# A change to a kernel

A Trainium2 kernel in Tile. Each change is traced through the code before it is run; then its result is given, and at the end why.

## The inputs

From the reference program:

~~~python
D_MODEL = 1024
BATCH = 1
SEQ = 256
DEPTH = 2
GRID_W = 64
CTX_LEN = 256
N_MIXERS = 2
N_LRU_LAYERS = (DEPTH + N_MIXERS - 1) // N_MIXERS
N_ATTN_LAYERS = DEPTH // N_MIXERS
D_RNN = D_MODEL
N_LRU_BLOCKS = 8
LRU_BLOCK = D_RNN // N_LRU_BLOCKS
CONV_W = 4
LRU_C = 8.0
HEAD_DIM = 64
N_HEADS = D_MODEL // HEAD_DIM
N_KV_HEADS = 4
KV_GROUP = N_HEADS // N_KV_HEADS
ROPE_THETA = 10000.0
Q_BLOCK = 128
N_EXPERTS = 16
N_EXPERT_GROUPS = 4
EXPERTS_PER_GROUP = N_EXPERTS // N_EXPERT_GROUPS
TOP_K = 2
EXPERT_FF = 512
N_MOD = 6
EPS = 1e-6
kernel_name = "hybrid_rglru_gqa_grouped_moe_dit"
~~~

The reference program's inputs, by name, type and shape:

~~~text
x: float32 [1, 256, 1024]
c: float32 [1, 1024]
ctx: float32 [1, 256, 1024]
c_ctx: float32 [1024]
ada_w: float32 [2, 1024, 6144]
ada_b: float32 [2, 6144]
norm_mix_w: float32 [2, 1024]
norm_ffn_w: float32 [2, 1024]
lru_in_w: float32 [1, 1024, 2048]
lru_conv_w: float32 [1, 4, 1024]
lru_conv_b: float32 [1, 1024]
lru_gate_a_w: float32 [1, 2, 8, 128, 128]
lru_gate_a_b: float32 [1, 2, 1024]
lru_gate_x_w: float32 [1, 2, 8, 128, 128]
lru_gate_x_b: float32 [1, 2, 1024]
lru_lambda: float32 [1, 2, 1024]
lru_out_w: float32 [1, 1024, 1024]
attn_qkv_w: float32 [1, 1024, 1536]
attn_q_norm_w: float32 [1, 64]
attn_k_norm_w: float32 [1, 64]
attn_o_w: float32 [1, 1024, 1024]
router_w: float32 [1024, 16]
router_b: float32 [16]
moe_w1: float32 [2, 16, 1024, 512]
moe_w3: float32 [2, 16, 1024, 512]
moe_w2: float32 [2, 16, 512, 1024]
~~~

## The kernel

This version passes the check below. Parts that the changes do not touch are left out, as marked.

~~~python
from contextlib import ExitStack
import concourse.bass as bass
import concourse.tile as tile
from concourse import mybir
from concourse._compat import with_exitstack
F32 = mybir.dt.float32
BF16 = mybir.dt.bfloat16
I32 = mybir.dt.int32
AF = mybir.ActivationFunctionType
ALU = mybir.AluOpType
AX = mybir.AxisListType
ET = mybir.EngineType
D = 1024
NK = 8
E = 16
FF = 512
EPS = 1e-6
NW = 7
FAR = 8192
FILL0, FILL1, FILL2 = range(0, 4), range(4, 10), range(10, 12)
C_ID, C_LT, C_IO, C_D2, C_D4 = 0, 128, 256, 512, 640
C_COS, C_SIN = 768, 896
C_LM = 1024
C_P = 1040
C_J = 1041
C_CG = 1044
C_N = 1108
@with_exitstack
def hybrid_kernel(ctx: ExitStack, tc: tile.TileContext, x, c, ctxt, c_ctx, ada_w, ada_b, norm_mix_w, norm_ffn_w,
# ... lines 30 to 33 left out
    PSUM = bass.MemoryType.PSUM
    cp = ctx.enter_context(tc.tile_pool(name="const", bufs=1))
    wp = ctx.enter_context(tc.tile_pool(name="weights", bufs=NW))
    ps = ctx.enter_context(tc.tile_pool(name="psum", bufs=8, space=PSUM))
    dp = ctx.enter_context(tc.tile_pool(name="dram", bufs=1, space=bass.MemoryType.DRAM))
    def bank(name="bank"):
        return ps.tile([128, 512], F32, tag="bank", name=name)
    def show(name, ap):
        if dbg is not None and name in dbg:
            nc.gpsimd.dma_start(dbg[name], ap)
    jobs = []
    live = {}
    state = {"sent": 0}
    counts, wanted = {}, {}
    def kview(w, n0, n1):
        return w[:, n0:n1].rearrange("(k p) f -> p k f", p=128)
    def add_job(key, parts):
        jobs.append((key, parts))
    def send():
# ... lines 53 to 56 left out
        t = wp.tile([128, 4096], F32, tag="w", name="w")
# ... lines 58 to 63 left out
        for lo, hi, src in parts:
# ... lines 65 to 69 left out
        live[key] = t
    def take(key):
        return live[key]
    def done(key):
        live.pop(key)
        send()
    def ada_job(i, n):
        add_job(("ada", i, n), [(0, 4096, kview(ada_w[i], n * 512, n * 512 + 512))])
# ... lines 78 to 92 left out
    def moe_jobs(i):
        for e in range(E):
            add_job(("w1", i, e), [(0, 4096, kview(moe_w1[i][e], 0, FF))])
            add_job(("w3", i, e), [(0, 4096, kview(moe_w3[i][e], 0, FF))])
            add_job(("w2", i, e), [(0, 4096, moe_w2[i][e].rearrange("(k p) f -> p k f", p=128))])
# ... lines 98 to 109 left out
    cst = cp.tile([128, C_N], F32, name="cst")
    nc.scalar.dma_start(cst, cf)
    ident = cst[:, C_ID:C_ID + 128]
    init = ExitStack()
    ip = init.enter_context(tc.tile_pool(name="init", bufs=1))
    crow = ip.tile([16, 128], F32, name="crow")
    nc.scalar.dma_start(crow[0:8, :], c_ctx.rearrange("(k p) -> k p", p=128))
    nc.scalar.dma_start(crow[8:16, :], c[0].rearrange("(k p) -> k p", p=128))
    xr = cp.tile([128, 4, D], F32, name="xr")
# ... lines 119 to 122 left out
    v1 = ip.tile([128, 128], F32, name="v1")
    v2 = ip.tile([128, 128], F32, name="v2")
    nc.gpsimd.memset(v2, 0.0)
    def rows(t, at, src):
        n = src.shape[0]
        nc.scalar.dma_start(t[at:at + n, :], src)
# ... lines 129 to 136 left out
    rw = cp.tile([128, NK, E], F32, name="rw")
    nc.scalar.dma_start(rw, router_w.rearrange("(k p) e -> p k e", p=128))
    rb = cp.tile([128, E], F32, name="rb")
    nc.scalar.dma_start(rb, router_b.unsqueeze(0).to_broadcast([128, E]))
    qkw = cp.tile([128, 2, 64], F32, name="qkw")
    nc.scalar.dma_start(qkw[:, 0, :], attn_q_norm_w.to_broadcast([128, 64]))
    nc.scalar.dma_start(qkw[:, 1, :], attn_k_norm_w.to_broadcast([128, 64]))
    eps = cp.tile([128, 1], F32, name="eps")
# ... lines 145 to 147 left out
    st = cp.tile([128, NK, 32], F32, name="st")
# ... lines 149 to 154 left out
    vt = cp.tile([128, 256], F32, name="vt")
# ... lines 156 to 160 left out
    lt_b = cp.tile([128, 128], BF16, name="lt_b")
    nc.vector.tensor_copy(lt_b, cst[:, C_LT:C_LT + 128])
    io_b = cp.tile([128, 256], BF16, name="io_b")
    nc.vector.tensor_copy(io_b, cst[:, C_IO:C_IO + 256])
    dup_b = cp.tile([128, 256], BF16, name="dup_b")
    nc.vector.tensor_copy(dup_b, cst[:, C_D2:C_D2 + 256])
    ones_b = cp.tile([128, 128], BF16, name="ones_b")
    nc.vector.memset(ones_b, 1.0)
    adT = [cp.tile([128, 48, 2], F32, name=f"adT{i}") for i in range(2)]
    adx = ctx.enter_context(tc.tile_pool(name="adx", bufs=2))
    def ada(i, n):
        w = take(("ada", i, n)).rearrange("p (k f) -> p k f", k=NK)
        pa = bank()
        for r in range(2):
            for g in range(4):
                nc.tensor.matmul(pa[32 * g:32 * g + 32, :], st[:, 4 * r + g, :], w[:, 4 * r + g, :],
                                 start=r == 0, stop=r == 1, skip_group_check=True, tile_position=(0, 32 * g))
        done(("ada", i, n))
        ra = adx.tile([128, 512], F32, tag="ra", name="ra")
        nc.scalar.activation(ra, pa, AF.Copy)
        pb = bank()
        for q in range(4):
            nc.tensor.transpose(pb[:, q * 128:(q + 1) * 128], ra[:, q * 128:(q + 1) * 128], ident)
        rs = adx.tile([128, 4, 2], F32, tag="rs", name="rs")
        nc.vector.tensor_reduce(rs, pb.rearrange("p (q g j) -> p q j g", q=4, g=4)[:, :, 0:2, :], AX.X, ALU.add)
        nc.vector.tensor_add(adT[i][:, 4 * n:4 * n + 4, :], rs,
                             adab[:, i * 48 + 4 * n:i * 48 + 4 * n + 4].unsqueeze(2).to_broadcast([128, 4, 2]))
    SH_M, SC_M, G_M, SH_F, SC_F, G_F = range(6)
    def vec(i, m):
        return adT[i][:, m * 8:m * 8 + 8, :]
    def scale_vec(i, m, gain0, name):
        t = cp.tile([128, NK, 2], F32, name=name)
        g = vt[:, gain0 + i * 8:gain0 + i * 8 + 8].unsqueeze(2).to_broadcast([128, NK, 2])
        nc.vector.scalar_tensor_tensor(t, vec(i, m), 1.0, g, ALU.add, ALU.mult)
        return t
    def spread(dst, v, j):
        for h in range(2):
            pb = bank()
            for k in range(4):
                nc.tensor.matmul(pb[:, k * 128:(k + 1) * 128], v[:, 4 * h + k, j:j + 1].to_broadcast([128, 128]),
                                 ident, start=True, stop=True)
            nc.scalar.activation(dst[:, h * 512:(h + 1) * 512], pb, AF.Copy)
    def rstds(pool, srcs, junk):
        n = len(srcs)
        ss = pool.tile([128, 4], F32, tag="ss", name="ss")
        for a, s in enumerate(srcs):
            nc.scalar.activation(junk, s, AF.Square, accum_out=ss[:, a:a + 1])
        nc.scalar.activation(ss[:, 0:n], ss[:, 0:n], AF.Sqrt, bias=eps, scale=1.0 / D)
        rr = pool.tile([128, 4], F32, tag="rr", name="rr")
        nc.vector.reciprocal(rr[:, 0:n], ss[:, 0:n])
        return rr
    def mixer_in(pool, i, hT):
        junk = pool.tile([128, D], F32, tag="junk", name="junk", bufs=1)
        rr = rstds(pool, [xr[:, a, :] for a in range(4)], junk)
        A = scale_vec(i, SC_M, 96, f"am{i}")
        B = vec(i, SH_M)
        for j in range(2):
            xn = pool.tile([128, 2, D], F32, tag="xn", name="xn")
# ... lines 219 to 229 left out
    class Router:
        def __init__(self, i, chunks, pool):
            self.i, self.chunks, self.pool = i, chunks, pool
            C = len(chunks)
            self.conds = sorted({a // 2 for a in chunks})
            self.hr = dp.tile([128 * C, D], F32, name=f"hr{i}")
            self.yr = dp.tile([256 * C, D], F32, name=f"yr{i}")
            self.lg = cp.tile([128, C, E], F32, name=f"lg{i}")
            self.gm, self.ab, self.bb = {}, {}, {}
            for j in self.conds:
                self.gm[j] = pool.tile([128, D], F32, name=f"gm{j}", bufs=1)
                self.ab[j] = pool.tile([128, D], F32, name=f"ab{j}", bufs=1)
                self.bb[j] = pool.tile([128, D], F32, name=f"bb{j}", bufs=1)
        def spreads(self):
            A = scale_vec(self.i, SC_F, 112, f"af{self.i}")
            for j in self.conds:
                spread(self.gm[j], vec(self.i, G_M), j)
                spread(self.ab[j], A, j)
                spread(self.bb[j], vec(self.i, SH_F), j)
        def residual(self, n, half, pb):
            a = self.chunks[n]
            sl = slice(half * 512, half * 512 + 512)
            t = self.pool.tile([128, 512], F32, tag="rt", name="rt")
            nc.vector.tensor_mul(t, pb, self.gm[a // 2][:, sl])
            nc.vector.tensor_add(xr[:, a, sl], xr[:, a, sl], t)
        def norm(self, n):
            q, a = self.pool, self.chunks[n]
            ss = q.tile([128, 1], F32, tag="ss", name="ss")
            junk = q.tile([128, D], BF16, tag="junk", name="junk", bufs=1)
# ... lines 259 to 261 left out
            h = q.tile([128, D], F32, tag="h", name="h")
# ... lines 263 to 268 left out
        def turn(self, n):
            h = self.h
            self.hT = hT = self.pool.tile([128, D], F32, tag="hT", name="hT", bufs=1)
            for s in range(2):
                pb = bank()
                for k in range(4):
                    kk = 4 * s + k
                    nc.tensor.transpose(pb[:, k * 128:(k + 1) * 128], h[:, kk * 128:(kk + 1) * 128], ident)
                if s == 0:
                    nc.scalar.activation(hT[:, 0:512], pb, AF.Copy)
                else:
                    nc.vector.tensor_copy(hT[:, 512:1024], pb)
        def logits(self, n):
            pl = bank()
            for k in range(NK):
                nc.tensor.matmul(pl[:, 0:E], self.hT[:, k * 128:(k + 1) * 128], rw[:, k, :], start=k == 0, stop=k == NK - 1)
            nc.vector.tensor_add(self.lg[:, n, :], pl[:, 0:E], rb)
    def project_out(R, src, key):
        w = [take((key, s)).rearrange("p (k f) -> p k f", k=4) for s in range(2)]
        C = len(R.chunks)
        for n in range(C + 1):
            for half in range(2):
                if n < C:
                    pb = bank()
                    for k in range(NK):
                        nc.tensor.matmul(pb, src[:, k, n * 128:(n + 1) * 128], w[k // 4][:, k % 4, half * 512:half * 512 + 512],
                                         start=k == 0, stop=k == NK - 1)
                if n > 0:
                    (R.turn, R.logits)[half](n - 1)
                if n < C:
                    R.residual(n, half, pb)
            if n < C:
                R.norm(n)
            if n == C - 1:
                done((key, 0))
                done((key, 1))
    for n in range(4):
        ada(0, n)
    k8 = cp.tile([128, 16], F32, name="k8")
    k8n = cp.tile([128, 16], F32, name="k8n")
    k4 = cp.tile([128, 16], F32, name="k4")
    sw = cp.tile([128, 4, 16], F32, name="sw")
    def lambda_terms():
        nl, w, s, s2 = (sw[:, a, :] for a in range(4))
# ... lines 313 to 330 left out
    with tc.tile_pool(name="big0", bufs=1) as bp:
        hctx = ExitStack()
        hp = hctx.enter_context(tc.tile_pool(name="h0", bufs=1))
        hT = hp.tile([128, NK, 512], F32, name="hT")
        yT = bp.tile([128, NK, 512], F32, name="yT")
        with tc.tile_pool(name="n0", bufs=2) as n0:
            mixer_in(n0, 0, hT)
        show("hT0", hT)
        with tc.tile_pool(name="m0", bufs=1) as mp:
            upad = [mp.tile([128, 2, 260], F32, name=f"upad{a}") for a in range(2)]
            for a in range(2):
                nc.gpsimd.memset(upad[a], 0.0)
            def front(b):
# ... lines 344 to 352 left out
                uc = mp.tile([128, 512], F32, tag="uc", name="uc", bufs=2)
# ... lines 354 to 359 left out
            def gate_mm(b, uc):
                g = take("gates").rearrange("p (m d n e) -> p m d n e", m=2, d=2, n=8)
                r = {}
                for m in range(2):
                    for d in range(2):
                        pg = bank()
                        nc.tensor.matmul(pg, g[:, m, d, b, :], uc, start=True, stop=True)
                        t = mp.tile([128, 512], F32, tag=f"g{m}{d}", name=f"g{m}{d}")
# ... lines 368 to 373 left out
            def back(b, uc, r, pg):
                e = {}
                for d in range(2):
                    col = d * 8 + b
                    e[d] = mp.tile([128, 512], F32, tag=f"e{d}", name=f"e{d}")
                    nc.scalar.activation(e[d], r[0, d], AF.Exp, scale=k8n[:, col:col + 1])
                    nc.scalar.activation(r[0, d], r[0, d], AF.Tanh, scale=k4[:, col:col + 1])
                gl = mp.tile([128, 512], F32, tag="gl", name="gl")
# ... lines 382 to 385 left out
                for d in range(2):
# ... lines 387 to 389 left out
                    h = mp.tile([128, 512], F32, tag=f"h{d}", name=f"h{d}")
# ... lines 391 to 400 left out
            def gelu_mm(b):
                w = take(("ing", b // 4)).rearrange("p (k f) -> p k f", k=NK)
                cs = slice((b % 4) * 128, (b % 4) * 128 + 128)
                pg = bank()
                for k in range(NK):
                    nc.tensor.matmul(pg, w[:, k, cs], hT[:, k, :], start=k == 0, stop=k == NK - 1)
                if b % 4 == 3:
                    done(("ing", b // 4))
                return pg
# ... lines 410 to 422 left out
        with tc.tile_pool(name="o0", bufs=2) as op:
# ... lines 424 to 429 left out
    def moe(R, filler):
        with ExitStack() as ctx2:
            moe_(R, ctx2.enter_context(tc.tile_pool(name=f"route{R.i}", bufs=1)), filler)
    def moe_(R, rp, filler):
        i, chunks, conds, hr, yr, lg = R.i, R.chunks, R.conds, R.hr, R.yr, R.lg
        C = len(chunks)
        T = 128 * C
        gf = {j: rp.tile([128, D], F32, name=f"gf{j}") for j in conds}
        with tc.tile_pool(name=f"r{i}", bufs=1) as q:
            filler()
            for j in conds:
                spread(gf[j], vec(i, G_F), j)
            def small(shape, name, dt=F32):
                return q.tile(shape, dt, name=name, bufs=1)
# ... lines 444 to 490 left out
            cn = rp.tile([128, E], I32, name="cn")
# ... lines 492 to 495 left out
            ps1 = rp.tile([128, C * E], F32, name="ps1")
# ... lines 497 to 502 left out
            V = rp.tile([128, C, E, 6], BF16, name="V")
# ... lines 504 to 512 left out
        ps1v = ps1.rearrange("p (c e) -> p c e", c=C)
        work = ExitStack()
        wk = work.enter_context(tc.tile_pool(name=f"moe{i}", bufs=2))
        def lists(es, b0, nb, pool, tag):
            ne = len(es)
            pr = bank()
            for x, e in enumerate(es):
                ohs = []
                for n in range(C):
                    oh = wk.tile([128, 256], BF16, tag="oh", name="oh", bufs=C + 1)
                    if b0 == 0:
                        nc.vector.tensor_scalar(oh[:, 0:128 * nb], io_b[:, 0:128 * nb], ps1v[:, n, e:e + 1], None, ALU.is_equal)
                    else:
                        nc.vector.tensor_scalar(oh[:, 0:128 * nb], io_b[:, 0:128 * nb], 128.0 * b0, ps1v[:, n, e:e + 1],
                                                ALU.add, ALU.is_equal)
                    ohs.append(oh)
                for b in range(nb):
                    at = (b * ne + x) * 6
                    for n in range(C):
                        nc.tensor.matmul(pr[:, at:at + 6], ohs[n][:, b * 128:(b + 1) * 128], V[:, n, e, :],
                                         start=n == 0, stop=n == C - 1)
            m = nb * ne
            w = m * 6
            r1 = wk.tile([128, w], BF16, tag=f"r1{tag}", name="r1", bufs=1)
            nc.vector.tensor_copy(r1, pr[:, 0:w])
            p2 = bank()
            for v in range(2):
                nc.tensor.matmul(p2[:, v * w:(v + 1) * w], dup_b[:, v * 128:(v + 1) * 128], r1, start=True, stop=True)
            r = wk.tile([128, 3, m, 6], F32, tag=f"r{tag}", name="r", bufs=1)
            nc.vector.tensor_copy(r[:, 0].rearrange("p e c -> p (e c)"), r1)
            gi = pool.tile([128, m], I32, tag=f"gi{tag}", name="gi")
            f = wk.tile([128, 3, m], F32, tag=f"f{tag}", name="f", bufs=1)
            nc.vector.scalar_tensor_tensor(f[:, 0], r[:, 0, :, 1], 128.0, r[:, 0, :, 0], ALU.mult, ALU.add)
            nc.vector.tensor_scalar(gi, f[:, 0], float(FAR), None, ALU.add)
            nc.vector.tensor_copy(r[:, 1:3].rearrange("p v e c -> p (v e c)"), p2[:, 0:2 * w])
            yi = pool.tile([128, 3, m], I32, tag=f"yi{tag}", name="yi")
            nc.vector.scalar_tensor_tensor(f, r[:, :, :, 2], 128.0, r[:, :, :, 0], ALU.mult, ALU.add)
            for v in range(3):
                nc.vector.tensor_scalar(yi[:, v], f[:, v], float(1 << v), cst[:, C_J + v:C_J + v + 1], ALU.mult, ALU.add)
            gt = pool.tile([128, 3, m], F32, tag=f"gt{tag}", name="gt")
            nc.vector.tensor_add(gt, r[:, :, :, 5], r[:, :, :, 4])
            nc.vector.tensor_add(gt, gt, r[:, :, :, 3])
            return {(e, b0 + b): (gi[:, b * ne + x:b * ne + x + 1], yi[:, :, b * ne + x:b * ne + x + 1],
                                  gt[:, :, b * ne + x:b * ne + x + 1]) for x, e in enumerate(es) for b in range(nb)}
        NX = 3
        xg = [wk.tile([128, D], F32, name=f"xg{a}", bufs=1) for a in range(NX)]
        xh = wk.tile([128, D], F32, name="xh", bufs=1)
        for t in xg + [xh]:
            nc.gpsimd.memset(t, 0.0)
        def gather(dst, idx, rows=128):
            nc.gpsimd.indirect_dma_start(out=dst[0:rows, :], out_offset=None, in_=hr[:, :],
                                         in_offset=bass.IndirectOffsetOnAxis(ap=idx[0:rows, :], axis=0),
                                         bounds_check=T - 1, oob_is_err=False)
        def turn(src, tag, bufs=2):
            hT = wk.tile([128, NK, 128], F32, tag=tag, name="hTe", bufs=bufs)
            for s in range(2):
                pb = bank()
                for k in range(4):
                    kk = 4 * s + k
                    nc.tensor.transpose(pb[:, k * 128:(k + 1) * 128], src[:, kk * 128:(kk + 1) * 128], ident)
                dst = hT[:, 4 * s:4 * s + 4, :].rearrange("p k t -> p (k t)")
                if s == 0:
                    nc.vector.tensor_copy(dst, pb)
                else:
                    nc.scalar.activation(dst, pb, AF.Copy)
            return hT
        def up(v, hT, W1, W3, s):
            G = 1 << v
            Tn = 128 // G
            fg = FF // G
            p1, p3 = bank(), bank()
            for pw, W in ((p1, W1), (p3, W3)):
                for k in range(NK):
                    for g in range(G):
                        nc.tensor.matmul(pw[g * Tn:(g + 1) * Tn, 0:fg], hT[:, k, 0:Tn], W[:, k, g * fg:(g + 1) * fg],
                                         start=k == 0, stop=k == NK - 1, skip_group_check=True)
            nc.scalar.activation(s[:, 0:fg], p1[:, 0:fg], AF.Silu)
            nc.vector.tensor_mul(s[:, 0:fg], s[:, 0:fg], p3[:, 0:fg])
        def down(v, s, W2, gt, yi):
            G = 1 << v
            Tn = 128 // G
            fg = FF // G
            nq = 4 // G
            pa = bank()
            aT = wk.tile([128, 512], F32, tag="aT", name="aT")
            for q in range(nq):
                nc.tensor.transpose(pa[:, q * 128:(q + 1) * 128], s[:, q * 128:(q + 1) * 128], ident)
            if nq > 1:
                hf = fg // 2
                nc.vector.tensor_copy(aT[:, 0:hf], pa[:, 0:hf])
                nc.scalar.activation(aT[:, hf:fg], pa[:, hf:fg], AF.Copy)
            else:
                nc.vector.tensor_copy(aT[:, 0:fg], pa[:, 0:fg])
            y = wk.tile([128, D], F32, tag="y", name="y")
            dg = D // G
            order = sorted(range(4), key=lambda f: (f % nq, f))
            for h in range(2 if G == 1 else 1):
                py = bank()
                wd = min(dg, 512)
                for z, f in enumerate(order):
                    g, q = divmod(f, nq)
                    for j in range(G):
                        nc.tensor.matmul(py[j * Tn:(j + 1) * Tn, 0:wd], aT[:, q * 128 + g * Tn:q * 128 + (g + 1) * Tn],
                                         W2[:, f, j * dg + h * 512:j * dg + h * 512 + wd],
                                         start=z == 0, stop=z == 3, skip_group_check=True)
                nc.scalar.activation(y[:, h * 512:h * 512 + wd], py[:, 0:wd], AF.Copy, scale=gt[:, v, :])
            nc.gpsimd.indirect_dma_start(out=yr[:, :].rearrange("r (g f) -> (r g) f", g=G),
                                         out_offset=bass.IndirectOffsetOnAxis(ap=yi[:, v, :], axis=0),
                                         in_=y[:, 0:dg], in_offset=None, bounds_check=2 * T * G - 1, oob_is_err=False)
        def pick(n, base, fn, vs=(0, 1, 2)):
            if len(vs) == 1:
                fn(vs[0])
                return
            with tc.If(n > base + (64 >> vs[0])) as cmp:
                fn(vs[0])
            with cmp.Else():
                pick(n, base, fn, vs[1:])
        main = [ET.PE, ET.Activation, ET.DVE, ET.Pool]
        info, nreg, npool = {}, {}, {}
        def fetch(e):
            npool[e] = nc.values_load(cn[0:1, e:e + 1], engines=[ET.Pool], min_val=0, max_val=T)
            with tc.If(npool[e] > 0):
                pick(npool[e], 0, lambda v: gather(xg[e % NX], info[e, 0][0], 128 >> v))
        def fetch_next(e):
            with tc.If(npool[e] > 128):
                gather(xh, info[e, 1][0])
        groups = {0: [0, 1], 2: [2, 3, 4, 5], 6: [6, 7, 8, 9, 10], 11: [11, 12, 13, 14, 15]}
        info.update(lists(groups[0], 0, 2, rp, "g0"))
        fetch(0)
        fetch(1)
        fetch_next(0)
        hTs = {0: turn(xg[0], "hTe")}
        for e in range(E):
            if e + 2 < E:
                if e + 2 in groups:
                    info.update(lists(groups[e + 2], 0, 2, rp, f"g{e + 2}"))
                fetch(e + 2)
            W1, W3, W2 = [take((w, i, e)).rearrange("p (k f) -> p k f", k=n) for w, n in (("w1", 8), ("w3", 8), ("w2", 4))]
            n = nc.values_load(cn[0:1, e:e + 1], engines=main, min_val=0, max_val=T)
            hT = hTs.pop(e)
            s = wk.tile([128, FF], F32, tag="s", name="s")
            s1 = wk.tile([128, FF], F32, tag="s1", name="s1", bufs=1)
            def rest(b):
                with tc.If(n > 128 * b):
                    one = lists([e], b, 1, wk, "x")[e, b]
                    gather(xh, one[0])
                    hT2 = turn(xh, "hTx", 1)
                    s2 = wk.tile([128, FF], F32, tag="s2", name="s2", bufs=1)
                    up(0, hT2, W1, W3, s2)
                    down(0, s2, W2, one[2], one[1])
                    if b + 1 < C:
                        rest(b + 1)
            with tc.If(n > 0):
                pick(n, 0, lambda v: up(v, hT, W1, W3, s))
                with tc.If(n > 128):
                    hT1 = turn(xh, "hTx", 1)
                    pick(n, 128, lambda v: up(v, hT1, W1, W3, s1))
                    if C > 2:
                        rest(2)
            if e + 1 < E:
                fetch_next(e + 1)
            done(("w1", i, e))
            done(("w3", i, e))
            if e + 1 < E:
                hTs[e + 1] = turn(xg[(e + 1) % NX], "hTe")
            with tc.If(n > 0):
                pick(n, 0, lambda v: down(v, s, W2, info[e, 0][2], info[e, 0][1]))
                with tc.If(n > 128):
                    pick(n, 128, lambda v: down(v, s1, W2, info[e, 1][2], info[e, 1][1]))
            if e + 1 < E:
                done(("w2", i, e))
        work.close()
        with tc.tile_pool(name=f"fin{i}", bufs=2) as q:
            for n, a in enumerate(chunks):
                yy = q.tile([128, 2, D], F32, tag="yy", name="yy")
# ... lines 688 to 699 left out
    with ExitStack() as hctx:
        hp = hctx.enter_context(tc.tile_pool(name="h1", bufs=1))
        hT = hp.tile([128, NK, 512], F32, name="hT1")
        bctx = ExitStack()
        bp = bctx.enter_context(tc.tile_pool(name="big1", bufs=1))
        kT = bp.tile([128, 4, 512], F32, name="kT")
        vv = bp.tile([128, 4, 256], F32, name="vv")
        qT = bp.tile([128, 8, 256], F32, name="qT")
        with tc.tile_pool(name="n1", bufs=2) as n1:
            mixer_in(n1, 1, hT)
        with ExitStack() as actx:
            ap = actx.enter_context(tc.tile_pool(name="a1", bufs=2))
            rope = ap.tile([128, 2, 2, 2, 64], F32, name="rope", bufs=1)
# ... lines 713 to 721 left out
            def project(key, chunk_list):
                w = take(key).rearrange("p (k f) -> p k f", k=NK)
                res = []
                for a in chunk_list:
                    pb = bank()
                    for k in range(NK):
                        nc.tensor.matmul(pb, hT[:, k, a * 128:(a + 1) * 128], w[:, k, :], start=k == 0, stop=k == NK - 1)
                    res.append(pb)
                done(key)
                return res
            def head_rstd(pbs, nh):
                n = len(pbs)
                ss = ap.tile([128, n, nh], F32, tag=f"hs{nh}", name="hss", bufs=1)
                for a, pb in enumerate(pbs):
                    sq = ap.tile([128, 512], F32, tag="sq", name="sq")
                    nc.scalar.activation(sq[:, 0:nh * 64], pb[:, 0:nh * 64], AF.Square)
                    nc.vector.tensor_reduce(ss[:, a, :], sq[:, 0:nh * 64].rearrange("p (h f) -> p h f", f=64), AX.X, ALU.add)
                nc.scalar.activation(ss, ss, AF.Sqrt, bias=eps, scale=1.0 / 64)
                nc.vector.reciprocal(ss, ss)
                return ss
            def rotate(dst, qn, m, n, nh):
                co = rope[:, m, n, 0, :].unsqueeze(1).to_broadcast([128, nh, 64])
                nc.vector.tensor_mul(dst, qn, co)
                dv = qn.rearrange("p h (a t f) -> p h a t f", a=2, t=2)
                sv = rope[:, m, n, 1, :].rearrange("p (a t f) -> p a t f", a=2, t=2)
                tmp = ap.tile([128, 512], F32, tag="rtmp", name="rtmp")
                tv = tmp[:, 0:nh * 64].rearrange("p (h a t f) -> p h a t f", a=2, t=2, f=16)
                for t in range(2):
                    for a2 in range(2):
                        nc.vector.tensor_mul(tv[:, :, a2, t, :], dv[:, :, a2, 1 - t, :],
                                             sv[:, a2, t, :].unsqueeze(1).to_broadcast([128, nh, 16]))
                nc.vector.tensor_add(dst, dst, tmp[:, 0:nh * 64].rearrange("p (h f) -> p h f", f=64))
            def keys(kvs):
                rs = head_rstd(kvs, 4)
                for a in range(4):
                    nc.scalar.activation(vv[:, a, :], kvs[a][:, 256:512], AF.Copy)
                    kn = ap.tile([128, 4, 64], F32, tag="kn", name="kn")
                    nc.vector.tensor_mul(kn, kvs[a][:, 0:256].rearrange("p (h f) -> p h f", f=64),
                                         rs[:, a, :].unsqueeze(2).to_broadcast([128, 4, 64]))
                    kd = ap.tile([128, 4, 2, 64], F32, tag="kd", name="kd")
# ... lines 762 to 770 left out
            def queries(half, qs):
                rs = head_rstd(qs, 8)
                for n in range(2):
                    qn = ap.tile([128, 8, 64], F32, tag="qn", name="qn")
                    nc.vector.tensor_mul(qn, qs[n].rearrange("p (h f) -> p h f", f=64),
                                         rs[:, n, :].unsqueeze(2).to_broadcast([128, 8, 64]))
                    qq = ap.tile([128, 8, 64], F32, tag="qq", name="qq")
# ... lines 778 to 792 left out
        with tc.tile_pool(name="a2", bufs=2) as ap:
            oT = hT[:, :, 0:256]
            pT, pes = {}, {}
            def score(pr, u, n):
# ... lines 797 to 800 left out
                mx = ap.tile([128, 2], F32, tag="mx", name="mx", bufs=4)
                nc.vector.tensor_reduce(mx[:, 0:1], sb, AX.X, ALU.max)
                nc.vector.tensor_scalar(mx[:, 0:1], mx[:, 0:1], -0.125, None, ALU.mult)
                pe = ap.tile([128, 512], F32, tag="pe", name="pe", bufs=4)
# ... lines 805 to 808 left out
            def flip(pr, u, n):
                if n == 0:
                    pT[pr, u] = ap.tile([128, 4, 256], F32, tag=f"pT{u}", name="pT")
                pe = pes.pop((pr, u, n))
                tb = bank()
                for s in range(4):
                    nc.tensor.transpose(tb[:, s * 128:(s + 1) * 128], pe[:, s * 128:(s + 1) * 128], ident)
                dst = pT[pr, u][:, :, n * 128:(n + 1) * 128]
                if n == 0:
                    nc.vector.tensor_copy(dst, tb.rearrange("p (s t) -> p s t", s=4))
                else:
                    nc.scalar.activation(dst, tb.rearrange("p (s t) -> p s t", s=4), AF.Copy)
            def weigh(pr):
                kv = pr // 2
                ob = bank()
                for s in range(4):
                    for u in range(2):
                        nc.tensor.matmul(ob[64 * u:64 * u + 64, 0:256], vv[:, s, kv * 64:kv * 64 + 64], pT[pr, u][:, s, :],
                                         start=s == 0, stop=s == 3, skip_group_check=True)
                nc.scalar.activation(oT[:, pr, :], ob[:, 0:256], AF.Copy)
# ... lines 829 to 838 left out
        with tc.tile_pool(name="o1", bufs=2) as op:
# ... lines 840 to 842 left out
    show("xr2", xr)
    moe(R1, lambda: [ada(1, n) for n in FILL2])
def _constants():
    import numpy as np
    a = np.zeros((128, C_N), np.float32)
    i = np.arange(128)
    a[:, C_ID:C_ID + 128] = np.eye(128)
    a[:, C_LT:C_LT + 128] = i[:, None] < i[None, :]
    a[:, C_IO:C_IO + 256] = np.arange(256) + 1
    a[:, C_D2:C_D2 + 128] = i[:, None] == i[None, :] % 64
    a[:, C_D4:C_D4 + 128] = i[:, None] == i[None, :] % 32
    half = np.float32(16)
    inv = np.float32(10000.0) ** (-np.arange(16, dtype=np.float32) / half)
    t = np.arange(256)
    for ax, pos in enumerate((t // 64, t % 64)):
        ang = pos.astype(np.float32)[:, None] * inv
        for n in range(2):
            co, si = np.cos(ang[n * 128:n * 128 + 128]), np.sin(ang[n * 128:n * 128 + 128])
            at = C_COS + n * 64 + ax * 32
            a[:, at:at + 16] = co
            a[:, at + 16:at + 32] = co
            at = C_SIN + n * 64 + ax * 32
            a[:, at:at + 16] = -si
            a[:, at + 16:at + 32] = si
    e = np.arange(4)
    a[:, C_LM:C_LM + 16] = (e[None, :] < e[:, None]).reshape(-1)
    a[:, C_P] = i
    for v in range(3):
        a[:, C_J + v] = FAR * (1 << v) + i // (128 >> v)
    a[:, C_CG:C_CG + 64] = np.repeat(np.arange(4) - FAR // 128, 16)
    return a
_INS = ['x', 'c', 'ctx', 'c_ctx', 'ada_w', 'ada_b', 'norm_mix_w', 'norm_ffn_w', 'lru_in_w', 'lru_conv_w', 'lru_conv_b',
        'lru_gate_a_w', 'lru_gate_a_b', 'lru_gate_x_w', 'lru_gate_x_b', 'lru_lambda', 'lru_out_w', 'attn_qkv_w',
        'attn_q_norm_w', 'attn_k_norm_w', 'attn_o_w', 'router_w', 'router_b', 'moe_w1', 'moe_w3', 'moe_w2']
_OUTS = [((1, 256, 1024), 'float32')]
def kernel(**inputs):
# ... lines 879 to 885 left out
    for name in _INS + ['consts']:
        a = _constants() if name == 'consts' else _np.ascontiguousarray(inputs[name])
        arrays[f"in_{name}_dram"] = a
        args.append(nc.dram_tensor(f"in_{name}_dram", a.shape, _mybir.dt.from_np(a.dtype), kind="ExternalInput").ap())
    for i, (shape, dtype) in enumerate(_OUTS):
        dt = _mybir.dt.from_np(_np.dtype(dtype))
        args.append(nc.dram_tensor(f"out_{i}_dram", shape, dt, kind="ExternalOutput").ap())
# ... lines 893 to 898 left out
~~~

## The check

Each version is built for the chip and then run in the instruction-level simulator with its race detector on. The run must end, and the outputs must be finite and agree with the reference within bounds. A version can fail by a data race, a semaphore race, a deadlock, NaN or inf, wrong values, a read of memory that it has not written, or a refusal by the build. The simulator fills memory that was never written with NaN and refuses most reads of bytes that still belong to an earlier tile. Tile gives a tile its slot at its first write; tiles of one tag take their slots in the order in which the code first writes them, while other ready work may be reordered; a deadlock over slots is found when the kernel is built.

## Change 1, to the kernel above

~~~diff
--- before.py
+++ after.py
@@ -34,10 +34,14 @@
     PSUM = bass.MemoryType.PSUM
     cp = ctx.enter_context(tc.tile_pool(name="const", bufs=1))
     wp = ctx.enter_context(tc.tile_pool(name="weights", bufs=NW))
-    ps = ctx.enter_context(tc.tile_pool(name="psum", bufs=8, space=PSUM))
+    banks = {}
+    def open_banks(name):
+        banks["ctx"] = ExitStack()
+        banks["pool"] = banks["ctx"].enter_context(tc.tile_pool(name=name, bufs=8, space=PSUM))
+    open_banks("psum0")
     dp = ctx.enter_context(tc.tile_pool(name="dram", bufs=1, space=bass.MemoryType.DRAM))
     def bank(name="bank"):
-        return ps.tile([128, 512], F32, tag="bank", name=name)
+        return banks["pool"].tile([128, 512], F32, tag="bank", name=name)
     def show(name, ap):
         if dbg is not None and name in dbg:
             nc.gpsimd.dma_start(dbg[name], ap)
@@ -434,11 +438,8 @@
         i, chunks, conds, hr, yr, lg = R.i, R.chunks, R.conds, R.hr, R.yr, R.lg
         C = len(chunks)
         T = 128 * C
-        gf = {j: rp.tile([128, D], F32, name=f"gf{j}") for j in conds}
         with tc.tile_pool(name=f"r{i}", bufs=1) as q:
             filler()
-            for j in conds:
-                spread(gf[j], vec(i, G_F), j)
             def small(shape, name, dt=F32):
                 return q.tile(shape, dt, name=name, bufs=1)
             G4 = C * 4
@@ -513,48 +514,55 @@
         ps1v = ps1.rearrange("p (c e) -> p c e", c=C)
         work = ExitStack()
         wk = work.enter_context(tc.tile_pool(name=f"moe{i}", bufs=2))
-        def lists(es, b0, nb, pool, tag):
-            ne = len(es)
-            pr = bank()
-            for x, e in enumerate(es):
-                ohs = []
+        banks["ctx"].close()
+        mp = work.enter_context(tc.tile_pool(name=f"psm{i}", bufs=2, space=PSUM))
+        def mbank(tag, bufs):
+            return mp.tile([128, 512], F32, tag=tag, name=tag, bufs=bufs)
+        class Lists:
+            def __init__(self, e, b0, nb, pool, tag):
+                self.e, self.b0, self.nb, self.pool, self.tag = e, b0, nb, pool, tag
+            def match(self):
+                self.ohs = []
+                w = 128 * self.nb
                 for n in range(C):
-                    oh = wk.tile([128, 256], BF16, tag="oh", name="oh", bufs=C + 1)
-                    if b0 == 0:
-                        nc.vector.tensor_scalar(oh[:, 0:128 * nb], io_b[:, 0:128 * nb], ps1v[:, n, e:e + 1], None, ALU.is_equal)
+                    oh = wk.tile([128, 256], BF16, tag="oh", name="oh", bufs=C)
+                    at = ps1v[:, n, self.e:self.e + 1]
+                    if self.b0 == 0:
+                        nc.vector.tensor_scalar(oh[:, 0:w], io_b[:, 0:w], at, None, ALU.is_equal)
                     else:
-                        nc.vector.tensor_scalar(oh[:, 0:128 * nb], io_b[:, 0:128 * nb], 128.0 * b0, ps1v[:, n, e:e + 1],
-                                                ALU.add, ALU.is_equal)
-                    ohs.append(oh)
-                for b in range(nb):
-                    at = (b * ne + x) * 6
+                        nc.vector.tensor_scalar(oh[:, 0:w], io_b[:, 0:w], 128.0 * self.b0, at, ALU.add, ALU.is_equal)
+                    self.ohs.append(oh)
+            def collect(self):
+                self.pr = mbank("ls", 1)
+                w = self.nb * 6
+                for b in range(self.nb):
                     for n in range(C):
-                        nc.tensor.matmul(pr[:, at:at + 6], ohs[n][:, b * 128:(b + 1) * 128], V[:, n, e, :],
-                                         start=n == 0, stop=n == C - 1)
-            m = nb * ne
-            w = m * 6
-            r1 = wk.tile([128, w], BF16, tag=f"r1{tag}", name="r1", bufs=1)
-            nc.vector.tensor_copy(r1, pr[:, 0:w])
-            p2 = bank()
-            for v in range(2):
-                nc.tensor.matmul(p2[:, v * w:(v + 1) * w], dup_b[:, v * 128:(v + 1) * 128], r1, start=True, stop=True)
-            r = wk.tile([128, 3, m, 6], F32, tag=f"r{tag}", name="r", bufs=1)
-            nc.vector.tensor_copy(r[:, 0].rearrange("p e c -> p (e c)"), r1)
-            gi = pool.tile([128, m], I32, tag=f"gi{tag}", name="gi")
-            f = wk.tile([128, 3, m], F32, tag=f"f{tag}", name="f", bufs=1)
-            nc.vector.scalar_tensor_tensor(f[:, 0], r[:, 0, :, 1], 128.0, r[:, 0, :, 0], ALU.mult, ALU.add)
-            nc.vector.tensor_scalar(gi, f[:, 0], float(FAR), None, ALU.add)
-            nc.vector.tensor_copy(r[:, 1:3].rearrange("p v e c -> p (v e c)"), p2[:, 0:2 * w])
-            yi = pool.tile([128, 3, m], I32, tag=f"yi{tag}", name="yi")
-            nc.vector.scalar_tensor_tensor(f, r[:, :, :, 2], 128.0, r[:, :, :, 0], ALU.mult, ALU.add)
-            for v in range(3):
-                nc.vector.tensor_scalar(yi[:, v], f[:, v], float(1 << v), cst[:, C_J + v:C_J + v + 1], ALU.mult, ALU.add)
-            gt = pool.tile([128, 3, m], F32, tag=f"gt{tag}", name="gt")
-            nc.vector.tensor_add(gt, r[:, :, :, 5], r[:, :, :, 4])
-            nc.vector.tensor_add(gt, gt, r[:, :, :, 3])
-            return {(e, b0 + b): (gi[:, b * ne + x:b * ne + x + 1], yi[:, :, b * ne + x:b * ne + x + 1],
-                                  gt[:, :, b * ne + x:b * ne + x + 1]) for x, e in enumerate(es) for b in range(nb)}
-        NX = 3
+                        nc.tensor.matmul(self.pr[:, b * 6:b * 6 + 6], self.ohs[n][:, b * 128:(b + 1) * 128],
+                                         V[:, n, self.e, :], start=n == 0, stop=n == C - 1)
+                self.r1 = wk.tile([128, w], BF16, tag=f"r1{self.tag}", name="r1", bufs=1)
+                nc.vector.tensor_copy(self.r1, self.pr[:, 0:w])
+            def index(self):
+                m, w, tag = self.nb, self.nb * 6, self.tag
+                for v in range(2):
+                    nc.tensor.matmul(self.pr[:, 64 + v * w:64 + (v + 1) * w], dup_b[:, v * 128:(v + 1) * 128], self.r1,
+                                     start=True, stop=True)
+                r = wk.tile([128, 3, m, 6], F32, tag=f"r{tag}", name="r", bufs=1)
+                nc.vector.tensor_copy(r[:, 0].rearrange("p e c -> p (e c)"), self.r1)
+                bufs = 1 if tag == "x" else 4
+                gi = self.pool.tile([128, m], I32, tag=f"gi{tag}", name="gi", bufs=bufs)
+                f = wk.tile([128, 3, m], F32, tag=f"f{tag}", name="f", bufs=1)
+                nc.vector.scalar_tensor_tensor(f[:, 0], r[:, 0, :, 1], 128.0, r[:, 0, :, 0], ALU.mult, ALU.add)
+                nc.vector.tensor_scalar(gi, f[:, 0], float(FAR), None, ALU.add)
+                nc.vector.tensor_copy(r[:, 1:3].rearrange("p v e c -> p (v e c)"), self.pr[:, 64:64 + 2 * w])
+                yi = self.pool.tile([128, 3, m], I32, tag=f"yi{tag}", name="yi", bufs=bufs)
+                nc.vector.scalar_tensor_tensor(f, r[:, :, :, 2], 128.0, r[:, :, :, 0], ALU.mult, ALU.add)
+                for v in range(3):
+                    nc.vector.tensor_scalar(yi[:, v], f[:, v], float(1 << v), cst[:, C_J + v:C_J + v + 1], ALU.mult, ALU.add)
+                gt = self.pool.tile([128, 3, m], F32, tag=f"gt{tag}", name="gt", bufs=bufs)
+                nc.vector.tensor_add(gt, r[:, :, :, 5], r[:, :, :, 4])
+                nc.vector.tensor_add(gt, gt, r[:, :, :, 3])
+                self.gi, self.yi, self.gt = gi, yi, gt
+        NX = 2
         xg = [wk.tile([128, D], F32, name=f"xg{a}", bufs=1) for a in range(NX)]
         xh = wk.tile([128, D], F32, name="xh", bufs=1)
         for t in xg + [xh]:
@@ -563,24 +571,18 @@
             nc.gpsimd.indirect_dma_start(out=dst[0:rows, :], out_offset=None, in_=hr[:, :],
                                          in_offset=bass.IndirectOffsetOnAxis(ap=idx[0:rows, :], axis=0),
                                          bounds_check=T - 1, oob_is_err=False)
-        def turn(src, tag, bufs=2):
-            hT = wk.tile([128, NK, 128], F32, tag=tag, name="hTe", bufs=bufs)
+        def turn(src, hT):
             for s in range(2):
-                pb = bank()
+                pb = mbank("tp", 2)
                 for k in range(4):
                     kk = 4 * s + k
                     nc.tensor.transpose(pb[:, k * 128:(k + 1) * 128], src[:, kk * 128:(kk + 1) * 128], ident)
-                dst = hT[:, 4 * s:4 * s + 4, :].rearrange("p k t -> p (k t)")
-                if s == 0:
-                    nc.vector.tensor_copy(dst, pb)
-                else:
-                    nc.scalar.activation(dst, pb, AF.Copy)
-            return hT
+                nc.vector.tensor_copy(hT[:, 4 * s:4 * s + 4, :].rearrange("p k t -> p (k t)"), pb)
         def up(v, hT, W1, W3, s):
             G = 1 << v
             Tn = 128 // G
             fg = FF // G
-            p1, p3 = bank(), bank()
+            p1, p3 = mbank("up", 2), mbank("up", 2)
             for pw, W in ((p1, W1), (p3, W3)):
                 for k in range(NK):
                     for g in range(G):
@@ -588,26 +590,21 @@
                                          start=k == 0, stop=k == NK - 1, skip_group_check=True)
             nc.scalar.activation(s[:, 0:fg], p1[:, 0:fg], AF.Silu)
             nc.vector.tensor_mul(s[:, 0:fg], s[:, 0:fg], p3[:, 0:fg])
-        def down(v, s, W2, gt, yi):
+        def flip(v, s, aT):
+            fg = FF >> v
+            pa = mbank("pa", 1)
+            for q in range(fg // 128):
+                nc.tensor.transpose(pa[:, q * 128:(q + 1) * 128], s[:, q * 128:(q + 1) * 128], ident)
+            nc.vector.tensor_copy(aT[:, 0:fg], pa[:, 0:fg])
+        def down(v, aT, W2, ls, b):
             G = 1 << v
             Tn = 128 // G
-            fg = FF // G
             nq = 4 // G
-            pa = bank()
-            aT = wk.tile([128, 512], F32, tag="aT", name="aT")
-            for q in range(nq):
-                nc.tensor.transpose(pa[:, q * 128:(q + 1) * 128], s[:, q * 128:(q + 1) * 128], ident)
-            if nq > 1:
-                hf = fg // 2
-                nc.vector.tensor_copy(aT[:, 0:hf], pa[:, 0:hf])
-                nc.scalar.activation(aT[:, hf:fg], pa[:, hf:fg], AF.Copy)
-            else:
-                nc.vector.tensor_copy(aT[:, 0:fg], pa[:, 0:fg])
             y = wk.tile([128, D], F32, tag="y", name="y")
             dg = D // G
             order = sorted(range(4), key=lambda f: (f % nq, f))
             for h in range(2 if G == 1 else 1):
-                py = bank()
+                py = mbank("py", 2)
                 wd = min(dg, 512)
                 for z, f in enumerate(order):
                     g, q = divmod(f, nq)
@@ -615,74 +612,111 @@
                         nc.tensor.matmul(py[j * Tn:(j + 1) * Tn, 0:wd], aT[:, q * 128 + g * Tn:q * 128 + (g + 1) * Tn],
                                          W2[:, f, j * dg + h * 512:j * dg + h * 512 + wd],
                                          start=z == 0, stop=z == 3, skip_group_check=True)
-                nc.scalar.activation(y[:, h * 512:h * 512 + wd], py[:, 0:wd], AF.Copy, scale=gt[:, v, :])
+                nc.vector.tensor_scalar(y[:, h * 512:h * 512 + wd], py[:, 0:wd], ls.gt[:, v, b:b + 1], None, ALU.mult)
             nc.gpsimd.indirect_dma_start(out=yr[:, :].rearrange("r (g f) -> (r g) f", g=G),
-                                         out_offset=bass.IndirectOffsetOnAxis(ap=yi[:, v, :], axis=0),
+                                         out_offset=bass.IndirectOffsetOnAxis(ap=ls.yi[:, v, b:b + 1], axis=0),
                                          in_=y[:, 0:dg], in_offset=None, bounds_check=2 * T * G - 1, oob_is_err=False)
-        def pick(n, base, fn, vs=(0, 1, 2)):
-            if len(vs) == 1:
-                fn(vs[0])
-                return
-            with tc.If(n > base + (64 >> vs[0])) as cmp:
-                fn(vs[0])
-            with cmp.Else():
-                pick(n, base, fn, vs[1:])
+        def pick(n, base, fn, none=None):
+            with tc.If(n > base + 64) as c0:
+                fn(0)
+            with c0.Else():
+                with tc.If(n > base + 32) as c1:
+                    fn(1)
+                with c1.Else():
+                    with tc.If(n > base) as c2:
+                        fn(2)
+                    if none is not None:
+                        with c2.Else():
+                            none()
         main = [ET.PE, ET.Activation, ET.DVE, ET.Pool]
-        info, nreg, npool = {}, {}, {}
+        info, npool = {}, {}
         def fetch(e):
             npool[e] = nc.values_load(cn[0:1, e:e + 1], engines=[ET.Pool], min_val=0, max_val=T)
-            with tc.If(npool[e] > 0):
-                pick(npool[e], 0, lambda v: gather(xg[e % NX], info[e, 0][0], 128 >> v))
+            pick(npool[e], 0, lambda v: gather(xg[e % NX], info[e].gi[:, 0:1], 128 >> v))
         def fetch_next(e):
             with tc.If(npool[e] > 128):
-                gather(xh, info[e, 1][0])
-        groups = {0: [0, 1], 2: [2, 3, 4, 5], 6: [6, 7, 8, 9, 10], 11: [11, 12, 13, 14, 15]}
-        info.update(lists(groups[0], 0, 2, rp, "g0"))
-        fetch(0)
-        fetch(1)
+                gather(xh, info[e].gi[:, 1:2])
+        def new_hT():
+            return wk.tile([128, NK, 128], F32, tag="hTe", name="hTe")
+        for e in range(3):
+            info[e] = Lists(e, 0, 2, rp, "m")
+            info[e].match()
+            info[e].collect()
+            info[e].index()
+            if e < 2:
+                fetch(e)
         fetch_next(0)
-        hTs = {0: turn(xg[0], "hTe")}
+        hT = new_hT()
+        turn(xg[0], hT)
+        fetch(2)
         for e in range(E):
-            if e + 2 < E:
-                if e + 2 in groups:
-                    info.update(lists(groups[e + 2], 0, 2, rp, f"g{e + 2}"))
-                fetch(e + 2)
             W1, W3, W2 = [take((w, i, e)).rearrange("p (k f) -> p k f", k=n) for w, n in (("w1", 8), ("w3", 8), ("w2", 4))]
             n = nc.values_load(cn[0:1, e:e + 1], engines=main, min_val=0, max_val=T)
-            hT = hTs.pop(e)
-            s = wk.tile([128, FF], F32, tag="s", name="s")
-            s1 = wk.tile([128, FF], F32, tag="s1", name="s1", bufs=1)
+            nxt = new_hT() if e + 1 < E else None
+            aT = wk.tile([128, 512], F32, tag="aT", name="aT", bufs=1)
+            aT1 = wk.tile([128, 512], F32, tag="aT1", name="aT1", bufs=1)
+            if e + 3 < E:
+                info[e + 3] = Lists(e + 3, 0, 2, rp, "m")
+                info[e + 3].match()
             def rest(b):
                 with tc.If(n > 128 * b):
-                    one = lists([e], b, 1, wk, "x")[e, b]
-                    gather(xh, one[0])
-                    hT2 = turn(xh, "hTx", 1)
-                    s2 = wk.tile([128, FF], F32, tag="s2", name="s2", bufs=1)
+                    one = Lists(e, b, 1, wk, "x")
+                    one.match()
+                    one.collect()
+                    one.index()
+                    gather(xh, one.gi)
+                    hT2 = wk.tile([128, NK, 128], F32, tag="hTx", name="hTx", bufs=1)
+                    turn(xh, hT2)
+                    s2 = wk.tile([128, FF], F32, tag="s", name="s2")
                     up(0, hT2, W1, W3, s2)
-                    down(0, s2, W2, one[2], one[1])
+                    aT2 = wk.tile([128, FF], F32, tag="aT2", name="aT2", bufs=1)
+                    flip(0, s2, aT2)
+                    down(0, aT2, W2, one, 0)
                     if b + 1 < C:
                         rest(b + 1)
-            with tc.If(n > 0):
-                pick(n, 0, lambda v: up(v, hT, W1, W3, s))
-                with tc.If(n > 128):
-                    hT1 = turn(xh, "hTx", 1)
-                    pick(n, 128, lambda v: up(v, hT1, W1, W3, s1))
-                    if C > 2:
-                        rest(2)
+            def ahead():
+                if e + 1 < E:
+                    turn(xg[(e + 1) % NX], nxt)
+            def first(v):
+                s = wk.tile([128, FF], F32, tag="s", name="s")
+                up(v, hT, W1, W3, s)
+                ahead()
+                flip(v, s, aT)
+                if v == 0:
+                    with tc.If(n > 128):
+                        hT1 = wk.tile([128, NK, 128], F32, tag="hTx", name="hTx", bufs=1)
+                        turn(xh, hT1)
+                        def again(v1):
+                            s1 = wk.tile([128, FF], F32, tag="s", name="s1")
+                            up(v1, hT1, W1, W3, s1)
+                            flip(v1, s1, aT1)
+                        pick(n, 128, again)
+                        if C > 2:
+                            rest(2)
+            def second(v):
+                down(v, aT, W2, info[e], 0)
+                if v == 0:
+                    with tc.If(n > 128):
+                        pick(n, 128, lambda v1: down(v1, aT1, W2, info[e], 1))
+            pick(n, 0, first, ahead)
+            if e + 3 < E:
+                info[e + 3].collect()
+            done(("w1", i, e))
+            done(("w3", i, e))
+            pick(n, 0, second)
+            if e + 3 < E:
+                info[e + 3].index()
+                fetch(e + 3)
             if e + 1 < E:
                 fetch_next(e + 1)
-            done(("w1", i, e))
-            done(("w3", i, e))
-            if e + 1 < E:
-                hTs[e + 1] = turn(xg[(e + 1) % NX], "hTe")
-            with tc.If(n > 0):
-                pick(n, 0, lambda v: down(v, s, W2, info[e, 0][2], info[e, 0][1]))
-                with tc.If(n > 128):
-                    pick(n, 128, lambda v: down(v, s1, W2, info[e, 1][2], info[e, 1][1]))
-            if e + 1 < E:
                 done(("w2", i, e))
+            hT = nxt
         work.close()
+        open_banks(f"psum{i + 1}")
         with tc.tile_pool(name=f"fin{i}", bufs=2) as q:
+            gf = {j: q.tile([128, D], F32, name=f"gf{j}", bufs=1) for j in conds}
+            for j in conds:
+                spread(gf[j], vec(i, G_F), j)
             for n, a in enumerate(chunks):
                 yy = q.tile([128, 2, D], F32, tag="yy", name="yy")
                 for s in range(2):
@@ -842,6 +876,7 @@
             project_out(R1, oT, "o")
     show("xr2", xr)
     moe(R1, lambda: [ada(1, n) for n in FILL2])
+    banks["ctx"].close()
 def _constants():
     import numpy as np
     a = np.zeros((128, C_N), np.float32)
~~~

### Trace

1. The hunks in the diff's order.
- Setup: `ps` becomes `banks["pool"]`, opened by `open_banks("psum0")` on its own ExitStack, 8 slots of tag "bank", before `dp` and `adx`.
- `moe_` head: `gf` and its `spread` calls leave `rp`.
- `banks["ctx"].close()` after `wk` opens. New PSUM pool `mp` with tags ls (1), tp (2), up (2), pa (1), py (2).
- `lists` becomes `Lists`, one expert each, one bank `pr`. "oh" bufs go from C+1 to C. `gi`, `yi`, `gt` get tag "m" with 4 slots, or tag "x" with 1.
- `NX` goes from 3 to 2.
- `turn` writes a given `hT`, VectorE only. `flip` is split from `down`. The `y` scaling moves to VectorE.
- `pick` gains an `n > base` test and a `none` arm.
- Expert loop: lists three experts ahead; `nxt`, `aT`, `aT1` created outside the Ifs; `s`, `s1`, `s2` share tag "s".
- Tail: `open_banks(f"psum{i + 1}")`, `gf` in `fin`, a last close.

2. PSUM space. `mp` needs 1+2+2+1+2 = 8 banks, and PSUM has 8. Is the old pool gone first? `banks["ctx"].close()` precedes the `mp` line, and `work.close()` precedes `open_banks`. Between them every printed call uses `mbank`. Closing psum0 is not in stack order against `dp`, `adx`, `rp` and `wk`, but those are not PSUM pools, and no PSUM pool sits above it. The Trainium skill does not say whether the builder checks that order; no printed line settles it.

3. Bank `pr` with nb = 2, w = 12. `collect` writes columns 0:6 (group b = 0, n = 0..C-1), then 6:12. The second `start` clears the bank's bits, but group 0 is complete and its data stays. `r1` copies 0:12. `index` writes 64:76 and 76:88, each with `start=True, stop=True`, and reads 64:88. Every column read has a writer.

4. Slot "ls" across Ifs. In trip e the order is: first pick, `collect(e+3)`, second pick, `index(e+3)`. Does anything inside the second pick want "ls"? `second` calls only `down`, which takes py. `rest` takes "ls" inside the first pick, after `index(e+2)` of the trip before has finished with it. One slot suffices for this tag.

5. `xg` with NX = 2. Prologue: `fetch(0)` to xg[0], `fetch(1)` to xg[1], `turn(xg[0], hT)`, `fetch(2)` to xg[0]. Trip 0: `ahead` turns xg[1], then `fetch(3)` fills xg[1]. Trip 5: turns xg[0] (expert 6), then `fetch(8)` fills xg[0]. Trip 12: turns xg[1] (expert 13), `fetch(15)` fills xg[1]. Trip 14 turns xg[1] for expert 15. Each gather follows the turn of the previous content in program order, and Tile tracks that write-after-read. `ahead` runs in all four arms of the pick, so `nxt` is fully written.

6. Tag "m", 4 slots. At `index(e+3)` the tiles of e+1, e+2, e+3 are live, and those of e were last read in the second pick. `gi` of e+1 is read by `fetch_next(e + 1)` in the same trip. Four covers it. `gi[:, 0:1]`, `yi[:, v, b:b + 1]` and `gt[:, v, b:b + 1]` match the old indices with ne = 1.

7. `hTe`, 2 slots: `hT` and `nxt` are live in the first pick, and `hT` is dead after it. `aT` is written in columns 0:fg; `down` reads up to (nq-1)·128+128 = 512, 256, 128 for v = 0, 1, 2, which equals fg. `aT1` is written and read under the same `n > 128` and the same v1. `xh`: `turn(xh, hT1)` comes before the gather in `rest`, and `fetch_next(e + 1)` comes after both picks. `tensor_scalar` on `py` has one PSUM tensor input and an fp32 SBUF pointer scalar, which VectorE allows.

8. Tag "oh", C slots. Is `rest` built? `moe_` has `if C > 2: rest(2)`. `project_out` and `Router` work on `chunks`, `xr` has 4 chunks, and `conds` is a set over `a // 2`. The moe(R0) call is not printed. The table at `C_CG` has 4×16 entries and layer 0's `yT` spans 512 tokens, so layer 0 has C = 4, and `rest(2)` and `rest(3)` are traced.

9. Trip e = 0, layer 0, in program order:
- `info[3].match()` writes four "oh" tiles before the pick. All 4 slots are taken.
- `pick(n, 0, first, ahead)` opens. Arm v = 0 enters `tc.If(n > 128)`, then `rest(2)` and `tc.If(n > 256)`.
- `one.match()` calls `wk.tile([128, 256], BF16, tag="oh", name="oh", bufs=C)` four more times in the same pool and tag.
- The pick closes. Only then does `info[3].collect()` read the first four tiles.

10. Can the inner write get a slot? A slot frees after all accessors of its tile, and the accessors of the outer four are the matmuls of `collect`. Those stand outside and after the If. An If block is scheduled as one unit, with nothing from outside interleaved.

11. Could reordering help? Tiles of one tag are first written in code order, so the outer `match` cannot move behind the If. Could `collect(3)` move ahead of the If? It needs the single "ls" slot. In code order `one.collect()` inside `rest` writes an "ls" tile first, and `info[3].collect()` writes the next. So `collect(3)` must follow the If. The cycle: inner "oh" write needs an outer slot, the outer slot needs `collect(3)`, `collect(3)` needs the inner "ls" tile written and released, and the inner "ls" matmuls need the inner "oh" tiles. This is fixed at build time whatever n is. In the old code `lists` wrote and consumed its "oh" tiles in one call, so none was held across an If.

12. Remaining places. `gf` now lives in `fin` and is written by `spread` before the loop over chunks; the loop body is left out. Tag "s" has 2 slots: `s` dies at `flip` before `s1` or `s2` is written. `done("w2")` keeps its condition. SBUF loses one `xg` and `gf` during the expert loop and gains `aT1`, `aT2`, so growth is small.

13. Weighing. The slot cycle on "oh" and "ls" in steps 9 to 11 is certain once C = 4, holds for trips 0 to 12 of layer 0, and is met during scheduling, before any simulation. The close order of psum0 is only a possible earlier refusal that no printed line shows. The expected first failure is a deadlock over slots found by the build.

Verdict before the run: it deadlocks (chance of passing: 4 in 100).

### Result

The version deadlocked.

~~~text
DeadlockException: Deadlock detected!
Tile oh_1948 (needed by I-1750, BassTileConditionalBlock from kernel.py::620) is waiting for a slot of tag 'oh' (without tag= or offset=, a tile's tag is its name) of pool 'moe0' (bufs=4); all of that tag's slots are held by oh_1742, oh_1744, oh_1746, oh_1748.
Tile w_2295 (needed by I-2296, InstDMACopy from kernel.py::73) is waiting for a slot of tag 'w' (without tag= or offset=, a tile's tag is its name) of pool 'weights' (bufs=7); all of that tag's slots are held by w_1113, w_1334, w_1336, w_1378, w_1399, w_1420, w_1441.
If the tiles on a line above must be live at the same time, raise bufs= for their tag or give some of them another tag.
  line 928, in kernel: with _tile.TileContext(nc) as tc:
~~~

## Trying a fix

Steps 9 to 11 found it: `oh_1742` to `oh_1748` are `info[3].match()`'s four tiles, `oh_1948` is the first inside `rest(2)`, and block I-1750 is the first pick. The `w_2295` line likely only follows from it. Outer and inner lists need separate "oh" slots.

~~~diff
--- before.py
+++ after.py
@@ -526,5 +526,5 @@
                 w = 128 * self.nb
                 for n in range(C):
-                    oh = wk.tile([128, 256], BF16, tag="oh", name="oh", bufs=C)
+                    oh = wk.tile([128, 256], BF16, tag=f"oh{self.tag}", name="oh", bufs=C)
                     at = ps1v[:, n, self.e:self.e + 1]
                     if self.b0 == 0:
~~~

Tag "ohm" holds the C tiles that cross the pick; "ohx" serves `rest`, where each `collect` frees its C tiles before the next `match`. For C = 4 the one-hot tiles take 4096 bytes per partition against the original 2560, while a 4096-byte `xg` and both `gf` tiles have left the loop. In code order "ls", "s", "hTe" and tag "m" have enough slots. The hidden risk is a later race or wrong value, since no simulation has run. Chance of passing: 87 in 100.

The patched version passed the check.

The run confirms that a separate tag for the lists of `rest` removes the deadlock and that nothing hidden behind it fails the check; the patched version was not run on a chip. The patch cures the fault. It keeps the matching three experts ahead and the full change, adds no order, and gives up only SBUF space: 2048 bytes per partition for "ohx" in layer 0.

## Why change 1 failed

The rule comes from the message and the code: a tag cannot have more tiles live than its `bufs`, and a tile written before an If and read after it stays live throughout the If, which is scheduled as one unit, unless its reads can be scheduled ahead of the If.

On a chip. The build stops while the instructions are being ordered, so no program exists and nothing reaches a chip.

The trace in hindsight. Steps 9 to 11 decided it. Step 12's "growth is small" has the wrong sign: the `xg` and the two `gf` tiles that leave layer 0's expert loop take 4 KiB per partition each, and the slots for "s", "s1" and "s2" fall from four to two of 2 KiB. Against that, `aT` goes from two slots to one while `aT1` and `aT2` add 2 KiB each, so SBUF use there shrinks.

Step 8 inferred C = 4 without the left-out call of `moe` for layer 0; the message's `bufs=4` in pool 'moe0' confirms it. The "ls" link of step 11 is not named in the message and stays likely. The doubt of steps 2 and 13 about closing psum0 out of stack order is settled: the patched version keeps those lines and builds. Step 12 left the body of the `fin` loop unseen; the patched version passes with `gf` moved there.

To carry over. When tiles are written before a `tc.If` and read after it, as when a change splits a helper, and the reads cannot be scheduled ahead of the If, list every tile of the same pool and tag requested inside that If, nested arms included. The held tiles plus all the inner ones should fit the tag's `bufs`, or the inner ones can take their own tag.
